# A change to a kernel

A Trainium2 kernel in Tile for eight cores. Each change is traced through the code before it is run; then its result is given, and at the end why.

## The inputs

From the reference program:

~~~python
D_MODEL = 1024
BATCH = 1
SEQ = 512
DEPTH = 1
CHUNK = 64
MIX_WIDTH = D_MODEL
A_HEADS = 8
A_KV_HEADS = 2
A_HEAD_DIM = 64
A_WIDTH = A_HEADS * A_HEAD_DIM
WINDOW = 128
WINDOW_CHUNKS = max(1, round(WINDOW / CHUNK))
B_HEADS = 4
B_KEY_DIM = 128
B_VAL_DIM = 128
B_WIDTH = B_HEADS * B_VAL_DIM
ROPE_BASE = 10000.0
GN_EPS = 1e-5
REL_BUCKETS = 32
REL_MAX_DIST = 128
N_GROUPS = 4
EXPERTS_PER_GROUP = 4
N_EXPERTS = N_GROUPS * EXPERTS_PER_GROUP
TOP_K_IN_GROUP = 2
D_EXPERT = 512
RMS_EPS = 1e-6
IN_SPLITS = [A_WIDTH, A_KV_HEADS * A_HEAD_DIM, A_KV_HEADS * A_HEAD_DIM,
             B_HEADS * B_KEY_DIM, B_HEADS * B_KEY_DIM, B_WIDTH, B_WIDTH]
IN_COLS = sum(IN_SPLITS)
kernel_name = "hymba_swa_sink_retention_hier_moe"
_drawn_inputs = setup_float32
def setup_float32(seed: int = 0) -> dict:
    key = jax.random.key(0)
    ks = jax.random.split(key, 17)
    f = jnp.float32
    nrm = lambda k, shape, s: jax.random.normal(k, shape, f) * s
    return {
        "x": nrm(ks[0], (BATCH, SEQ, D_MODEL), 1.0),
        "norm1_g": 1.0 + nrm(ks[1], (DEPTH, D_MODEL), 0.01),
        "w_in": nrm(ks[2], (DEPTH, D_MODEL, IN_COLS), D_MODEL ** -0.5),
        "attn_sinks": nrm(ks[3], (DEPTH, A_HEADS), 0.5),
        "rel_bias": nrm(ks[4], (REL_BUCKETS, A_HEADS), 0.5),
        "ret_gn_g": 1.0 + nrm(ks[5], (DEPTH, B_WIDTH), 0.01),
        "w_out": nrm(ks[6], (DEPTH, MIX_WIDTH, D_MODEL), MIX_WIDTH ** -0.5),
        "norm2_g": 1.0 + nrm(ks[7], (DEPTH, D_MODEL), 0.01),
        "router_group_w": nrm(ks[8], (DEPTH, D_MODEL, N_GROUPS), D_MODEL ** -0.5),
        "router_group_b": nrm(ks[9], (DEPTH, N_GROUPS), 0.01),
        "router_expert_w": nrm(ks[10], (DEPTH, D_MODEL, N_EXPERTS), D_MODEL ** -0.5),
        "router_expert_b": nrm(ks[11], (DEPTH, N_EXPERTS), 0.01),
        "w_gate": nrm(ks[12], (DEPTH, N_EXPERTS, D_MODEL, D_EXPERT), D_MODEL ** -0.5),
        "w_up": nrm(ks[13], (DEPTH, N_EXPERTS, D_MODEL, D_EXPERT), D_MODEL ** -0.5),
        "w_down": nrm(ks[14], (DEPTH, N_EXPERTS, D_EXPERT, D_MODEL), D_EXPERT ** -0.5),
        "final_norm_g": 1.0 + nrm(ks[15], (D_MODEL,), 0.01),
    }
def setup_float32(seed=0):
    import zlib
    import numpy as np
    out = dict(_drawn_inputs(seed))
    spreads = {}
    factors = {'norm1_g': 3.044,
     'attn_sinks': 64.0,
     'ret_gn_g': 5.344,
     'norm2_g': 4.455,
     'router_group_b': 36.768,
     'router_expert_b': 16.765,
     'final_norm_g': 32.846}
    for name, (base, spread) in spreads.items():
        noise = np.random.default_rng([zlib.crc32(name.encode()), seed]).standard_normal(out[name].shape)
        drawn = base * np.exp(spread * noise) if base else spread * noise
        out[name] = __import__('jax').numpy.asarray(drawn.astype(out[name].dtype))
    for name, factor in factors.items():
        out[name] = (out[name] * factor).astype(out[name].dtype)
    return out
def setup_inputs():
    return {k: jnp.asarray(v).astype(jnp.bfloat16) for k, v in setup_float32(0).items()}
~~~

## The kernel

This version passes the check below. Lines that stand in the diff are not repeated here, as marked.

~~~python
import math
import numpy as np
from concourse import mybir
import concourse.bass as bass
F32 = mybir.dt.float32
BF = mybir.dt.bfloat16
I32 = mybir.dt.int32
ALU = mybir.AluOpType
# ... lines 9 to 14 stand in the diff
        "w_gate": (None, CORES, None, None),
        "w_up": (None, CORES, None, None),
        "w_down": (None, CORES, None, None),
    }
def _bucket(rel):
    n = np.abs(rel)
    large = 8 + (
        np.log(np.maximum(n, 1).astype(np.float32) / np.float32(8))
        / np.float32(math.log(16))
        * np.float32(8)
    ).astype(np.int32)
    large = np.minimum(large, 15)
    return np.where(rel > 0, 16, 0) + np.where(n < 8, n, large)
def _tables():
    import ml_dtypes
    bf = ml_dtypes.bfloat16
    t = {}
    inv = (10000.0 ** (-np.arange(64, dtype=np.float32) / np.float32(64))).astype(np.float32)
    ang = (np.arange(512, dtype=np.float32)[:, None] * inv[None]).astype(np.float32)
    cos, sin = np.cos(ang.astype(np.float64)), np.sin(ang.astype(np.float64))
    rot = np.concatenate([cos, -sin, sin], axis=1).astype(np.float32)
    t["rot"] = np.ascontiguousarray(rot.reshape(4, 128, 192).transpose(1, 0, 2))
    m = np.arange(128)[:, None]
    n = np.arange(512)[None, :]
    dec = np.zeros((4, 128, 512), np.float64)
    for h in range(4):
        g = 1.0 - 2.0 ** (-5.0 - h)
        ok = (m // 64) <= (n // 64)
        dec[h] = np.where(ok, g ** np.abs(n - m), 0.0) * 128.0**-0.5
    t["dec"] = dec.astype(np.float32)
    rel = np.arange(-191, 128)
    t["onehot"] = (np.arange(32)[:, None] == _bucket(rel)[None, :]).astype(bf)
    q = np.arange(128)[:, None]
    col = np.arange(192)[None, :]
    jw = col - 64 * (q // 64)
    t["amask"] = np.where((jw >= 0) & (jw < 128), 0.0, -1e30).astype(np.float32)
    p = np.arange(128)
    c32 = np.zeros((128, 256), np.float32)
# ... lines 53 to 60 stand in the diff
    for a in range(4):
        for b in range(16):
            cb[np.arange(8) * 16 + b, 512 + a * 64 + a * 16 + b] = 1.0
    t["cb"] = cb.astype(bf)
    return t
def kernel(tc, ins, outs):
    nc = tc.nc
    pid = nc.partition_id()
    T = {k: nc.inline_tensor(v, name="tab_" + k) for k, v in _tables().items()}
    scr = nc.dram_tensor("bias_scratch", [128 * 319], F32, kind="Internal")
    x = ins["x"][0]
    w_in = ins["w_in"][0]
    out = outs[0][0]
    V, S, P, PE = nc.vector, nc.scalar, nc.gpsimd, nc.tensor
    from contextlib import ExitStack
# ... lines 76 to 94 stand in the diff
            (512 + 64 * (pid // 4), 320, 64),
# ... lines 96 to 121 stand in the diff
        g2b = T1([128, 8], BF, "g2b")
        P.dma_start(out=g2b[:], in_=ins["norm2_g"][0].rearrange("(k p) -> p k", p=128))
        rwb = T1([128, 8, 20], BF, "rwb")
        P.dma_start(out=rwb[:, :, 0:4], in_=ins["router_group_w"][0].rearrange("(k p) e -> p k e", p=128))
        P.dma_start(out=rwb[:, :, 4:20], in_=ins["router_expert_w"][0].rearrange("(k p) e -> p k e", p=128))
        rbb = T1([64, 20], BF, "rbb")
        P.dma_start(out=rbb[:, 0:4], in_=ins["router_group_b"][0:1, :].partition_broadcast(64))
# ... lines 129 to 137 stand in the diff
        for e in range(2):
# ... lines 139 to 157 stand in the diff
        P.tensor_tensor(rw[:], rwb[:], g2[:].unsqueeze(2).to_broadcast([128, 8, 20]), ALU.mult)
        rbias = T1([64, 20], F32, "rbias")
# ... lines 160 to 299 stand in the diff
        mh = T1([128, 4, 128], BF, "mh")
# ... lines 301 to 318 stand in the diff
        lg_ps = ps.tile([64, 20], F32, name="lgps", tag="a")
        for d in range(8):
# ... lines 321 to 335 stand in the diff
        S.activation(eg[:], lg[:, 0:4], ACT.Exp, bias=rt[:, 3:4], accum_out=rt[:, 4:5])
        pen = T1([64, 4], F32, "pen")
        V.tensor_scalar(pen[:], lg[:, 0:4], rt[:, 2:3], -1e30, ALU.is_lt, ALU.mult)
        em = T1([64, 16], F32, "em")
        V.tensor_tensor(
            em[:].rearrange("p (g e) -> p g e", g=4), lg[:, 4:20].rearrange("p (g e) -> p g e", g=4),
            pen[:].unsqueeze(2).to_broadcast([64, 4, 4]), ALU.add,
        )
        v8 = T1([64, 8], F32, "v8")
        V.max(v8[:], em[:])
# ... lines 346 to 362 stand in the diff
        V.tensor_scalar(mk[:], cw[:], 0.0, None, ALU.is_gt)
        pos_ps = ps.tile([128, 4, 2], F32, name="posps", tag="a")
        PE.matmul(pos_ps[:], lhsT=cb[:, 128:256], rhs=mk[:], start=True, stop=False)
        for s in range(3):
            n = 3 - s
            PE.matmul(
                pos_ps[:, s + 1 : 4, :], lhsT=cb[:, 256:384], rhs=mk[:, s : s + 1, :].to_broadcast([128, n, 2]), start=False, stop=s == 2
            )
        cnt_ps = ps.tile([128, 2], F32, name="cntps", tag="a")
        for s in range(4):
            PE.matmul(cnt_ps[:], lhsT=cb[:, 256:384], rhs=mk[:, s, :], start=s == 0, stop=s == 3)
        pm = T1([128, 4, 2], F32, "pm")
        V.tensor_scalar(pm[:], mk[:], -4096.0, 4096.0, ALU.mult, ALU.add)
        V.tensor_tensor(pm[:], pm[:], pos_ps[:], ALU.add)
# ... lines 377 to 429 stand in the diff
                            yp[:, h, :], lhsT=ac[:, f, :], rhs=wd[:, e, f, 512 * h : 512 * h + 512], start=f == 0, stop=f == 3
                        )
# ... lines 432 to 478 stand in the diff
~~~

## The check

Each version is built for the chip and then run in the instruction-level simulator with its race detector on. The run must end, and the outputs must be finite and agree with the reference within bounds. A version can fail by a data race, a semaphore race, a deadlock, NaN or inf, wrong values, a read of memory that it has not written, or a refusal by the build. The simulator fills memory that was never written with NaN and refuses most reads of bytes that still belong to an earlier tile. Tile gives a tile its slot at its first write; tiles of one tag take their slots in the order in which the code first writes them, while other ready work may be reordered; a deadlock over slots is found when the kernel is built. The race detector takes semaphore waits and drains, with what follows from them, as order. Queue order serves between TensorE's matmuls and transposes, except in the row-tile case below; on another engine it does not order a compute instruction's write after an earlier compute instruction's read, whatever the distance. It also counts as data races, when nothing orders them, two engines on one PSUM bank and 32-partition quadrant, reads included; two matmuls from different row tiles of one tiling mode into one bank and quadrant; and two Pool instructions in which different Q7 cores both read or both write the same 16 partitions, the cores being counted from each operand's start partition. A wait on an engine's compute instruction covers its earlier compute instructions. Most reads of SBUF or PSUM bytes last written under another tensor's name are refused, padding included.

## Change 1, to the kernel above

~~~diff
--- before.py
+++ after.py
@@ -9,6 +9,7 @@
 ACT = mybir.ActivationFunctionType
 AX = mybir.AxisListType
 CORES = ("core_a", "core_b", "hbm")
+CAP = 96
 G8 = [list(range(8))]
 def input_shard_spec():
     return {
@@ -53,8 +54,8 @@
     c32[:, 0:128] = np.eye(128)
     c32[:, 128:256] = ((p[:, None] % 16 == p[None, :] % 16) & (p[:, None] // 32 == p[None, :] // 32)) / 128.0
     t["c32"] = c32
+    t["ident"] = np.eye(128).astype(bf)
     cb = np.zeros((128, 4 * 128 + 256), np.float32)
-    cb[:, 0:128] = np.eye(128)
     cb[:, 128:256] = p[:, None] < p[None, :]
     cb[:, 256:384] = 1.0
     cb[:, 384:512] = p[None, :]
@@ -76,19 +77,20 @@
     with ExitStack() as es:
         cp = es.enter_context(tc.sbuf_pool(name="cp", bufs=1))
         wp = es.enter_context(tc.sbuf_pool(name="wp", bufs=2))
-        ps = es.enter_context(tc.psum_pool(name="ps", bufs=4))
-        pb = es.enter_context(tc.psum_pool(name="pb", bufs=2))
         def T1(shape, dt, name, tag=None):
             return cp.tile(shape, dt, name=name, tag=tag or name)
+        idb = T1([128, 128], BF, "idb")
         xt = T1([128, 4, 1024], BF, "xt", "s0")
-        for t in range(4):
-            nc.sync.dma_start(out=xt[:, t, :], in_=x[128 * t : 128 * t + 128, :])
-        cb = T1([128, 768], BF, "cb")
-        nc.scalar.dma_start(out=cb[:], in_=T["cb"][:, :])
         g1b = T1([128, 8], BF, "g1b")
+        nc.sync.dma_start(out=xt[:, 0, :], in_=x[0:128, :])
+        nc.sync.dma_start(out=xt[:, 1, :], in_=x[128:256, :])
+        nc.scalar.dma_start(out=idb[:], in_=T["ident"][:, :])
         nc.scalar.dma_start(out=g1b[:], in_=ins["norm1_g"][0].rearrange("(k p) -> p k", p=128))
+        nc.sync.dma_start(out=xt[:, 2, :], in_=x[256:384, :])
+        nc.sync.dma_start(out=xt[:, 3, :], in_=x[384:512, :])
         win = T1([128, 8, 576], BF, "win", "s3")
-        segs = [
+        wv = w_in.rearrange("(k p) c -> p k c", p=128)
+        for src, dst, n in (
             (768 + 128 * (pid // 2), 0, 128),
             (1280 + 128 * (pid // 2), 128, 128),
             (64 * pid, 256, 64),
@@ -96,26 +98,27 @@
             (640 + 64 * (pid // 4), 384, 64),
             (1792 + 64 * pid, 448, 64),
             (2304 + 64 * pid, 512, 64),
-        ]
-        wv = w_in.rearrange("(k p) c -> p k c", p=128)
-        for src, dst, n in segs:
+        ):
             nc.sync.dma_start(out=win[:, :, dst : dst + n], in_=wv[:, :, bass.ds(src, n)])
-        c32 = T1([128, 256], F32, "c32")
-        P.dma_start(out=c32[:], in_=T["c32"][:, :])
         oh = T1([32, 319], BF, "oh")
         P.dma_start(out=oh[:], in_=T["onehot"][:, :])
         rb = T1([32, 1], BF, "rb")
         P.dma_start(out=rb[:], in_=ins["rel_bias"][:, bass.ds(pid, 1)])
+        c32 = T1([128, 256], F32, "c32")
+        nc.sync.dma_start(out=c32[:], in_=T["c32"][:, :])
         rot = T1([128, 4, 192], F32, "rot")
-        P.dma_start(out=rot[:], in_=T["rot"][:, :, :])
-        amask = T1([128, 192], F32, "amask")
-        P.dma_start(out=amask[:], in_=T["amask"][:, :])
+        nc.sync.dma_start(out=rot[:], in_=T["rot"][:, :, :])
         sinkb = T1([128, 1], BF, "sinkb")
         P.dma_start(out=sinkb[:], in_=ins["attn_sinks"][0:1, bass.ds(pid, 1)].partition_broadcast(128))
         gnb = T1([128, 64], BF, "gnb")
         P.dma_start(out=gnb[:], in_=ins["ret_gn_g"][0:1, bass.ds(64 * pid, 64)].partition_broadcast(128))
+        amask = T1([128, 192], F32, "amask")
+        P.dma_start(out=amask[:], in_=T["amask"][:, :])
         dec = T1([128, 512], F32, "dec")
-        P.dma_start(out=dec[:], in_=T["dec"][bass.ds(pid // 2, 1)].rearrange("o m n -> (o m) n"))
+        nc.sync.dma_start(out=dec[:], in_=T["dec"][bass.ds(pid // 2, 1)].rearrange("o m n -> (o m) n"))
+        wo = T1([128, 8, 1024], BF, "wo")
+        nc.sync.dma_start(out=wo[0:64], in_=ins["w_out"][0, 0:512, :].rearrange("(r p) d -> p r d", p=64))
+        nc.sync.dma_start(out=wo[64:128], in_=ins["w_out"][0, 512:1024, :].rearrange("(r p) d -> p r d", p=64))
         xo = T1([64, 1024], BF, "xo")
         for a in range(4):
             P.dma_start(out=xo[16 * a : 16 * a + 16, :], in_=x[bass.ds(128 * a + 16 * pid, 16), :])
@@ -129,9 +132,8 @@
         P.dma_start(out=rbb[:, 4:20], in_=ins["router_expert_b"][0:1, :].partition_broadcast(64))
         gfb = T1([64, 1024], BF, "gfb")
         P.dma_start(out=gfb[:], in_=ins["final_norm_g"].rearrange("(o d) -> o d", o=1).partition_broadcast(64))
-        wo = T1([128, 8, 1024], BF, "wo")
-        nc.sync.dma_start(out=wo[0:64], in_=ins["w_out"][0, 0:512, :].rearrange("(r p) d -> p r d", p=64))
-        nc.sync.dma_start(out=wo[64:128], in_=ins["w_out"][0, 512:1024, :].rearrange("(r p) d -> p r d", p=64))
+        cb = T1([128, 768], BF, "cb")
+        P.dma_start(out=cb[:], in_=T["cb"][:, :])
         wg = T1([128, 2, 8, 512], BF, "wg")
         wu = T1([128, 2, 8, 512], BF, "wu")
         wd = T1([128, 2, 4, 1024], BF, "wd")
@@ -139,19 +141,150 @@
             nc.sync.dma_start(out=wg[:, e], in_=ins["w_gate"][0, e].rearrange("(k p) f -> p k f", p=128))
             nc.sync.dma_start(out=wu[:, e], in_=ins["w_up"][0, e].rearrange("(k p) f -> p k f", p=128))
             nc.sync.dma_start(out=wd[:, e], in_=ins["w_down"][0, e].rearrange("(k p) f -> p k f", p=128))
-        identb = cb[:, 0:128]
+        identb = idb[:]
         ident = c32[:, 0:128]
         mhalf = T1([128, 4], F32, "mhalf")
         V.memset(mhalf[:], -0.5)
         def rsqrt(o, i, eps):
             V.tensor_scalar(o, i, eps, None, ALU.add)
             P.tensor_tensor(o, o, mhalf[0 : o.shape[0], 0 : o.shape[1]], ALU.pow)
+        fp_ctx = tc.psum_pool(name="fp", bufs=6)
+        fp = fp_ctx.__enter__()
+        pj_ctx = tc.psum_pool(name="pjp", bufs=2)
+        pjp = pj_ctx.__enter__()
+        def PS(shape, name, dt=F32):
+            return fp.tile(shape, dt, name=name, tag="a")
         g1 = T1([128, 8], F32, "g1")
         V.tensor_scalar(g1[:], g1b[:], 32.0, None, ALU.mult)
+        xh = T1([128, 8, 512], BF, "xh", "s1")
+        xl = T1([128, 8, 512], BF, "xl", "s2")
+        ssq = T1([128, 4], F32, "ssq")
+        rs1 = T1([128, 4], F32, "rs1")
+        for t in range(2):
+            junk = wp.tile([128, 1024], BF, name="junk")
+            S.activation(junk[:], xt[:, t, :], ACT.Square, accum_out=ssq[:, t : t + 1])
+        for k in range(8):
+            tp = PS([128, 512], "tp", BF)
+            for t in range(4):
+                PE.transpose(tp[:, 128 * t : 128 * t + 128], xt[:, t, 128 * k : 128 * k + 128], identb)
+            S.activation(xh[:, k, :], tp[:], ACT.Copy, scale=g1[:, k : k + 1])
+            V.scalar_tensor_tensor(xl[:, k, :], tp[:], g1[:, k : k + 1], xh[:, k, :], ALU.mult, ALU.subtract)
+        for t in range(2, 4):
+            junk = wp.tile([128, 1024], BF, name="junk")
+            S.activation(junk[:], xt[:, t, :], ACT.Square, accum_out=ssq[:, t : t + 1])
+        for t in range(2):
+            rsqrt(rs1[:, 2 * t : 2 * t + 2], ssq[:, 2 * t : 2 * t + 2], 1024e-6)
+        fps = PS([128, 512], "fps")
+        PE.matmul(fps[:, 0:319], lhsT=rb[:].to_broadcast([32, 128]), rhs=oh[:], start=True, stop=True)
+        fsb = T1([128, 319], F32, "fsb")
+        V.tensor_copy(fsb[:], fps[:, 0:319])
+        P.dma_start(out=scr[:].rearrange("(q c) -> q c", c=319), in_=fsb[:])
+        bias = T1([128, 192], F32, "bias")
+        P.dma_start(out=bias[:], in_=scr[127 : 127 + 128 * 318].rearrange("(q c) -> q c", c=318)[:, 0:192])
+        P.tensor_tensor(bias[:], bias[:], amask[:], ALU.add)
         sink = T1([128, 1], F32, "sink")
         P.tensor_copy(sink[:], sinkb[:])
         gn = T1([128, 64], F32, "gn")
         P.tensor_scalar(gn[:], gnb[:], 0.5, None, ALU.mult)
+        snd = T1([128, 4, 192], F32, "snd")
+        qk = T1([128, 4, 256], F32, "qk", "qk")
+        pa = T1([128, 4, 128], F32, "pa")
+        pr = T1([128, 4, 192], F32, "pr")
+        qT = T1([128, 512], F32, "qT")
+        kT = T1([128, 512], F32, "kT")
+        aqT = T1([64, 512], F32, "aqT")
+        akT = T1([64, 512], F32, "akT")
+        sds, pts, sms = [], [], []
+        def proj(t, c0, c1, name):
+            pj = pjp.tile([128, 512], F32, name=name, tag="pj")
+            for k in range(8):
+                for i, src in enumerate((xh, xl)):
+                    PE.matmul(
+                        pj[:, 0 : c1 - c0], lhsT=src[:, k, 128 * t : 128 * t + 128], rhs=win[:, k, c0:c1],
+                        start=k == 0 and i == 0, stop=k == 7 and i == 1,
+                    )
+            return pj
+        for t in range(4):
+            pj = proj(t, 0, 384, "pjq")
+            r = rs1[:, t : t + 1]
+            S.activation(pa[:, t, :], pj[:, 256:384], ACT.Copy, scale=r)
+            tcs = wp.tile([128, 2, 2, 64], F32, name="tcs")
+            tsn = wp.tile([128, 2, 2, 64], F32, name="tsn")
+            pv = pj[:, 0:256].rearrange("p (g h d) -> p g h d", g=2, h=2)
+            cosb = rot[:, t, 0:64].unsqueeze(1).to_broadcast([128, 4, 64])
+            V.scalar_tensor_tensor(
+                tcs[:].rearrange("p g h d -> p (g h) d"), pj[:, 0:256].rearrange("p (g d) -> p g d", g=4), r, cosb, ALU.mult, ALU.mult
+            )
+            for h in range(2):
+                sb = rot[:, t, 64 + 64 * h : 128 + 64 * h].unsqueeze(1).to_broadcast([128, 2, 64])
+                V.scalar_tensor_tensor(tsn[:, :, h, :], pv[:, :, 1 - h, :], r, sb, ALU.mult, ALU.mult)
+            V.tensor_tensor(
+                qk[:, t, :], tcs[:].rearrange("p g h d -> p (g h d)"), tsn[:].rearrange("p g h d -> p (g h d)"), ALU.add
+            )
+            c = slice(128 * t, 128 * t + 128)
+            tqa = PS([64, 256], "tqa")
+            PE.transpose(tqa[:, 0:128], pa[:, t, 0:64], ident)
+            PE.transpose(tqa[:, 128:256], pa[:, t, 64:128], ident)
+            S.copy(aqT[:, c], tqa[:, 0:128])
+            S.copy(akT[:, c], tqa[:, 128:256])
+            lo = 64 if t == 0 else 0
+            sa = PS([128, 192], "sa")
+            PE.matmul(sa[:, lo:192], lhsT=aqT[:, c], rhs=akT[:, 128 * t - 64 + lo : 128 * t + 128], start=True, stop=True)
+            pt_ = T1([128, 256], F32, f"pt{t}")
+            P.memset(pt_[:, 0:64], 0.0)
+            V.scalar_tensor_tensor(pt_[:, 64 + lo : 256], sa[:, lo:192], 0.125, bias[:, lo:192], ALU.mult, ALU.add)
+            sm = T1([128, 8], F32, f"sm{t}")
+            V.tensor_reduce(sm[:, 0:1], pt_[:, 64 + lo : 256], AX.X, ALU.max)
+            V.tensor_scalar(sm[:, 1:2], sm[:, 0:1], sink[:], -1.0, ALU.max, ALU.mult)
+            S.activation(pt_[:, 64 + lo : 256], pt_[:, 64 + lo : 256], ACT.Exp, bias=sm[:, 1:2], accum_out=sm[:, 2:3])
+            S.activation(sm[:, 3:4], sink[:], ACT.Exp, bias=sm[:, 1:2])
+            V.tensor_tensor(sm[:, 4:5], sm[:, 2:3], sm[:, 3:4], ALU.add)
+            V.reciprocal(sm[:, 5:6], sm[:, 4:5])
+            sms.append(sm)
+            tq = PS([128, 256], "tq")
+            PE.transpose(tq[:, 0:128], qk[:, t, 0:128], ident)
+            PE.transpose(tq[:, 128:256], qk[:, t, 128:256], ident)
+            S.copy(qT[:, c], tq[:, 0:128])
+            V.tensor_copy(kT[:, c], tq[:, 128:256])
+            sp_ = PS([128, 512], "sps")
+            for m in range(t + 1):
+                PE.matmul(
+                    sp_[:, 128 * (t - m) : 128 * (t - m) + 128], lhsT=kT[:, 128 * m : 128 * m + 128], rhs=qT[:, c], start=True, stop=True
+                )
+            sd = T1([128, 128 * (t + 1)], F32, f"sd{t}")
+            V.tensor_tensor(sd[:], sp_[:, 0 : 128 * (t + 1)], dec[:, 0 : 128 * (t + 1)], ALU.mult)
+            sds.append(sd)
+            pT = PS([128, 256], "pT")
+            if t:
+                PE.transpose(pT[:, 0:128], pt_[:, 0:128], ident)
+            PE.transpose(pT[:, 128:256], pt_[:, 128:256], ident)
+            pTs = T1([128, 256], F32, f"pTs{t}")
+            a0 = 0 if t else 128
+            S.copy(pTs[:, a0:256], pT[:, a0:256])
+            pts.append(pTs)
+        for t in range(4):
+            pj = proj(t, 384, 576, "pjv")
+            r = rs1[:, t : t + 1]
+            S.activation(pr[:, t, :], pj[:, 0:192], ACT.Copy, scale=r)
+            th = wp.tile([128, 64], F32, name="th")
+            S.activation(th[:], pr[:, t, 128:192], ACT.Tanh, scale=0.5)
+            P.tensor_scalar(th[:], th[:], 1.0, None, ALU.add)
+            P.tensor_tensor(th[:], th[:], pr[:, t, 128:192], ALU.mult)
+            P.tensor_tensor(snd[:, t, 128:192], th[:], gn[:], ALU.mult)
+            ya = PS([128, 128], "ya")
+            if t:
+                PE.matmul(ya[:, 0:64], lhsT=pts[t][:, 0:128], rhs=pr[:, t - 1, 0:64], start=True, stop=False)
+            PE.matmul(ya[:, 0:64], lhsT=pts[t][:, 128:256], rhs=pr[:, t, 0:64], start=t == 0, stop=True)
+            for m in range(t + 1):
+                PE.matmul(
+                    ya[:, 64:128], lhsT=sds[t][:, 128 * (t - m) : 128 * (t - m) + 128], rhs=pr[:, m, 64:128], start=m == 0, stop=m == t
+                )
+            S.activation(snd[:, t, 0:64], ya[:, 0:64], ACT.Copy, scale=sms[t][:, 5:6])
+            V.tensor_copy(snd[:, t, 64:128], ya[:, 64:128])
+        pj_ctx.__exit__(None, None, None)
+        fp_ctx.__exit__(None, None, None)
+        ps = es.enter_context(tc.psum_pool(name="ps", bufs=4, reuse_waits="tile"))
+        pb = es.enter_context(tc.psum_pool(name="pb", bufs=2, reuse_waits="tile"))
         g2 = T1([128, 8], F32, "g2")
         P.tensor_scalar(g2[:], g2b[:], 32.0, None, ALU.mult)
         rw = T1([128, 8, 20], F32, "rw")
@@ -160,140 +293,38 @@
         P.tensor_copy(rbias[:], rbb[:])
         gf = T1([64, 1024], F32, "gf")
         P.tensor_scalar(gf[:], gfb[:], 32.0, None, ALU.mult)
-        fps = ps.tile([128, 512], F32, name="fps", tag="a")
-        PE.matmul(fps[:, 0:319], lhsT=rb[:].to_broadcast([32, 128]), rhs=oh[:], start=True, stop=True)
-        fsb = T1([128, 319], F32, "fsb")
-        V.tensor_copy(fsb[:], fps[:, 0:319])
-        nc.scalar.dma_start(out=scr[:].rearrange("(q c) -> q c", c=319), in_=fsb[:])
-        bias = T1([128, 192], F32, "bias")
-        nc.scalar.dma_start(out=bias[:], in_=scr[127 : 127 + 128 * 318].rearrange("(q c) -> q c", c=318)[:, 0:192])
-        P.tensor_tensor(bias[:], bias[:], amask[:], ALU.add)
-        xh = T1([128, 8, 512], BF, "xh", "s1")
-        xl = T1([128, 8, 512], BF, "xl", "s2")
-        for k in range(8):
-            tp = ps.tile([128, 512], BF, name="tp", tag="a")
-            for t in range(4):
-                PE.transpose(tp[:, 128 * t : 128 * t + 128], xt[:, t, 128 * k : 128 * k + 128], identb)
-            S.activation(xh[:, k, :], tp[:], ACT.Copy, scale=g1[:, k : k + 1])
-            V.scalar_tensor_tensor(xl[:, k, :], tp[:], g1[:, k : k + 1], xh[:, k, :], ALU.mult, ALU.subtract)
-        ssq = T1([128, 4], F32, "ssq")
-        rs1 = T1([128, 4], F32, "rs1")
-        for t in range(4):
-            junk = wp.tile([128, 1024], BF, name="junk")
-            S.activation(junk[:], xt[:, t, :], ACT.Square, accum_out=ssq[:, t : t + 1])
-        rsqrt(rs1[:], ssq[:], 1024e-6)
-        qk = T1([128, 4, 256], F32, "qk", "qk")
-        pr = T1([128, 4, 320], F32, "pr")
-        qT = T1([128, 512], F32, "qT")
-        kT = T1([128, 512], F32, "kT")
-        aqT = T1([64, 512], F32, "aqT")
-        akT = T1([64, 512], F32, "akT")
-        for t in range(4):
-            pj = pb.tile([128, 2, 512], F32, name="pj")
-            for k in range(8):
-                for i, src in enumerate((xh, xl)):
-                    st, sp = (k == 0 and i == 0), (k == 7 and i == 1)
-                    lw = src[:, k, 128 * t : 128 * t + 128]
-                    PE.matmul(pj[:, 0, 0:256], lhsT=lw, rhs=win[:, k, 0:256], start=st, stop=sp)
-                    PE.matmul(pj[:, 1, 0:320], lhsT=lw, rhs=win[:, k, 256:576], start=st, stop=sp)
-            r = rs1[:, t : t + 1]
-            S.activation(pr[:, t, :], pj[:, 1, 0:320], ACT.Copy, scale=r)
-            tcs = wp.tile([128, 2, 2, 64], F32, name="tcs")
-            tsn = wp.tile([128, 2, 2, 64], F32, name="tsn")
-            pv = pj[:, 0, 0:256].rearrange("p (g h d) -> p g h d", g=2, h=2)
-            cosb = rot[:, t, 0:64].unsqueeze(1).to_broadcast([128, 4, 64])
-            V.scalar_tensor_tensor(
-                tcs[:].rearrange("p g h d -> p (g h) d"), pj[:, 0, 0:256].rearrange("p (g d) -> p g d", g=4), r, cosb, ALU.mult, ALU.mult
-            )
-            for h in range(2):
-                sb = rot[:, t, 64 + 64 * h : 128 + 64 * h].unsqueeze(1).to_broadcast([128, 2, 64])
-                V.scalar_tensor_tensor(tsn[:, :, h, :], pv[:, :, 1 - h, :], r, sb, ALU.mult, ALU.mult)
-            V.tensor_tensor(
-                qk[:, t, :], tcs[:].rearrange("p g h d -> p (g h d)"), tsn[:].rearrange("p g h d -> p (g h d)"), ALU.add
-            )
-            c = slice(128 * t, 128 * t + 128)
-            tq = ps.tile([128, 512], F32, name="tq", tag="a")
-            PE.transpose(tq[:, 0:128], qk[:, t, 0:128], ident)
-            PE.transpose(tq[:, 128:256], qk[:, t, 128:256], ident)
-            PE.transpose(tq[0:64, 256:384], pr[:, t, 0:64], ident)
-            PE.transpose(tq[0:64, 384:512], pr[:, t, 64:128], ident)
-            V.tensor_copy(qT[:, c], tq[:, 0:128])
-            S.copy(kT[:, c], tq[:, 128:256])
-            V.tensor_copy(aqT[:, c], tq[0:64, 256:384])
-            S.copy(akT[:, c], tq[0:64, 384:512])
-        snd = T1([128, 4, 192], F32, "snd")
-        th = T1([128, 4, 64], F32, "th")
-        S.activation(th[:], pr[:, :, 256:320], ACT.Tanh, scale=0.5)
-        V.scalar_tensor_tensor(th[:], th[:], 1.0, pr[:, :, 256:320], ALU.add, ALU.mult)
-        P.tensor_tensor(snd[:, :, 128:192], th[:], gn[:].unsqueeze(1).to_broadcast([128, 4, 64]), ALU.mult)
-        sd = []
-        for m in range(4):
-            n = 512 - 128 * m
-            sp_ = ps.tile([128, 512], F32, name="sps", tag="a")
-            PE.matmul(sp_[:, 0:n], lhsT=kT[:, 128 * m : 128 * m + 128], rhs=qT[:, 128 * m : 512], start=True, stop=True)
-            d = T1([128, n], F32, f"sd{m}")
-            V.tensor_tensor(d[:], sp_[:, 0:n], dec[:, 0:n], ALU.mult)
-            sd.append(d)
-        op_ = ps.tile([128, 4, 64], F32, name="ops", tag="a")
-        for n in range(4):
-            for m in range(n + 1):
-                PE.matmul(
-                    op_[:, n, :], lhsT=sd[m][:, 128 * (n - m) : 128 * (n - m) + 128], rhs=pr[:, m, 192:256], start=m == 0, stop=m == n
-                )
-        S.copy(snd[:, :, 64:128], op_[:])
-        for t in range(4):
-            lo = 64 if t == 0 else 0
-            sa = ps.tile([128, 512], F32, name="sa", tag="a")
-            PE.matmul(
-                sa[:, lo:192], lhsT=aqT[:, 128 * t : 128 * t + 128], rhs=akT[:, 128 * t - 64 + lo : 128 * t + 128], start=True, stop=True
-            )
-            pt_ = wp.tile([128, 256], F32, name="pt_")
-            P.memset(pt_[:, 0:64], 0.0)
-            V.scalar_tensor_tensor(pt_[:, 64 + lo : 256], sa[:, lo:192], 0.125, bias[:, lo:192], ALU.mult, ALU.add)
-            sm = wp.tile([128, 8], F32, name="sm")
-            V.tensor_reduce(sm[:, 0:1], pt_[:, 64 + lo : 256], AX.X, ALU.max)
-            V.tensor_scalar(sm[:, 1:2], sm[:, 0:1], sink[:], -1.0, ALU.max, ALU.mult)
-            S.activation(pt_[:, 64 + lo : 256], pt_[:, 64 + lo : 256], ACT.Exp, bias=sm[:, 1:2], accum_out=sm[:, 2:3])
-            S.activation(sm[:, 3:4], sink[:], ACT.Exp, bias=sm[:, 1:2])
-            V.tensor_tensor(sm[:, 4:5], sm[:, 2:3], sm[:, 3:4], ALU.add)
-            V.reciprocal(sm[:, 5:6], sm[:, 4:5])
-            pT = ps.tile([128, 512], F32, name="pT", tag="a")
-            if t:
-                PE.transpose(pT[:, 0:128], pt_[:, 0:128], ident)
-            PE.transpose(pT[:, 128:256], pt_[:, 128:256], ident)
-            pTs = wp.tile([128, 256], F32, name="pTs")
-            a0 = 0 if t else 128
-            V.tensor_copy(pTs[:, a0:256], pT[:, a0:256])
-            ya = ps.tile([128, 512], F32, name="ya", tag="a")
-            if t:
-                PE.matmul(ya[:, 0:64], lhsT=pTs[:, 0:128], rhs=pr[:, t - 1, 128:192], start=True, stop=False)
-            PE.matmul(ya[:, 0:64], lhsT=pTs[:, 128:256], rhs=pr[:, t, 128:192], start=t == 0, stop=True)
-            S.activation(snd[:, t, 0:64], ya[:, 0:64], ACT.Copy, scale=sm[:, 5:6])
+        def warm(dep, n):
+            w = ps.tile([128, 512], F32, name="warm", tag="a")
+            for _ in range(n):
+                PE.matmul(w[0 : dep.shape[1], :], lhsT=dep, rhs=wo[0 : dep.shape[0], 0, 0:512], start=True, stop=True)
         rcv = T1([128, 4, 192], F32, "rcv")
         with tc.collective(replica_groups=G8, shared_outs=[rcv[:]], sems=1) as cc:
             inc = cc.remote_dma_broadcast_einops(
                 rcv[:], snd[:], remote_sem=cc.sems[0], rearrange="R (S b) a f -> S (R b) a f", sizes={"b": 16}
             )
             cc.wait_inc(cc.sems[0], inc, acquire=[rcv[:]])
+        warm(snd[:, 3, 0:64].bitcast(BF), 6)
         st = T1([128, 4, 2], F32, "st")
         sq = T1([128, 4, 64], F32, "sq")
+        S.activation(sq[:], rcv[:, :, 64:128], ACT.Square)
         V.tensor_reduce(st[:, :, 0:1], rcv[:, :, 64:128], AX.X, ALU.add)
-        S.activation(sq[:], rcv[:, :, 64:128], ACT.Square)
         V.tensor_reduce(st[:, :, 1:2], sq[:], AX.X, ALU.add)
+        warm(rcv[:, 0, 0:64].bitcast(BF), 3)
         gps = ps.tile([128, 8], F32, name="gps", tag="a")
         PE.matmul(gps[:], lhsT=c32[:, 128:256], rhs=st[:].rearrange("p a s -> p (a s)"), start=True, stop=True)
         mu = T1([128, 4], F32, "mu")
         vr = T1([128, 4], F32, "vr")
         gv = gps[:].rearrange("p (a s) -> p a s", s=2)
         V.tensor_copy(mu[:], gv[:, :, 0])
-        V.tensor_tensor(vr[:], mu[:], mu[:], ALU.mult)
-        V.tensor_tensor(vr[:], gv[:, :, 1], vr[:], ALU.subtract)
-        rsqrt(vr[:], vr[:], 1e-5)
+        V.scalar_tensor_tensor(vr[:], mu[:], -1.0, mu[:], ALU.mult, ALU.mult)
+        V.scalar_tensor_tensor(vr[:], vr[:], 1e-5, gv[:, :, 1], ALU.add, ALU.add)
+        P.tensor_tensor(vr[:], vr[:], mhalf[:], ALU.pow)
         mix = T1([128, 4, 128], F32, "mix")
-        P.tensor_copy(mix[:, :, 0:64], rcv[:, :, 0:64])
+        S.copy(mix[:, :, 0:64], rcv[:, :, 0:64])
         V.tensor_tensor(mix[:, :, 64:128], rcv[:, :, 64:128], mu[:].unsqueeze(2).to_broadcast([128, 4, 64]), ALU.subtract)
+        V.tensor_tensor(mix[:, :, 64:128], mix[:, :, 64:128], rcv[:, :, 128:192], ALU.mult)
         V.tensor_tensor(mix[:, :, 64:128], mix[:, :, 64:128], vr[:].unsqueeze(2).to_broadcast([128, 4, 64]), ALU.mult)
-        V.tensor_tensor(mix[:, :, 64:128], mix[:, :, 64:128], rcv[:, :, 128:192], ALU.mult)
+        warm(mu[:, 0:4].bitcast(BF), 8)
         mT = ps.tile([128, 512], F32, name="mT", tag="a")
         for a in range(4):
             PE.transpose(mT[:, 128 * a : 128 * a + 128], mix[:, a, :], ident)
@@ -301,18 +332,20 @@
         ml = T1([128, 4, 128], BF, "ml")
         S.copy(mh[:].rearrange("p a c -> p (a c)"), mT[:])
         V.tensor_tensor(ml[:].rearrange("p a c -> p (a c)"), mT[:], mh[:].rearrange("p a c -> p (a c)"), ALU.subtract)
-        x1p = ps.tile([128, 8, 64], F32, name="x1p", tag="a")
-        for d in range(8):
-            PE.matmul(x1p[:, d, :], lhsT=xo[:, 128 * d : 128 * d + 128], rhs=identb[0:64, 0:64], start=True, stop=False)
-            for rr in range(8):
-                for i, src in enumerate((mh, ml)):
-                    PE.matmul(
-                        x1p[:, d, :].rearrange("p (a b) -> p a b", a=4), lhsT=wo[:, rr, 128 * d : 128 * d + 128],
-                        rhs=src[:, :, 16 * rr : 16 * rr + 16], start=False, stop=rr == 7 and i == 1,
-                    )
         x1T = T1([128, 8, 64], F32, "x1T")
-        S.copy(x1T[:, 0:4], x1p[:, 0:4])
-        V.tensor_copy(x1T[:, 4:8], x1p[:, 4:8])
+        for hf in range(2):
+            x1p = ps.tile([128, 4, 64], F32, name="x1p", tag="a")
+            for dd in range(4):
+                d = 4 * hf + dd
+                PE.matmul(x1p[:, dd, :], lhsT=xo[:, 128 * d : 128 * d + 128], rhs=identb[0:64, 0:64], start=True, stop=False)
+                for rr in range(8):
+                    for i, src in enumerate((mh, ml)):
+                        PE.matmul(
+                            x1p[:, dd, :].rearrange("p (a b) -> p a b", a=4), lhsT=wo[:, rr, 128 * d : 128 * d + 128],
+                            rhs=src[:, :, 16 * rr : 16 * rr + 16], start=False, stop=rr == 7 and i == 1,
+                        )
+            S.copy(x1T[:, 4 * hf : 4 * hf + 2], x1p[:, 0:2])
+            V.tensor_copy(x1T[:, 4 * hf + 2 : 4 * hf + 4], x1p[:, 2:4])
         x1t = pb.tile([64, 1024], F32, name="x1t", tag="pj")
         for d in range(8):
             PE.transpose(x1t[:, 128 * d : 128 * d + 128], x1T[:, d, :], ident)
@@ -321,15 +354,14 @@
             PE.matmul(lg_ps[:], lhsT=x1T[:, d, :], rhs=rw[:, d, :], start=d == 0, stop=d == 7)
         rt = T1([64, 16], F32, "rt")
         junk2 = T1([64, 1024], F32, "junk2", "qk")
-        S.activation(junk2[:], x1t[:], ACT.Square, accum_out=rt[:, 0:1])
-        rsqrt(rt[:, 1:2], rt[:, 0:1], 1024e-6)
+        for hf in range(2):
+            S.activation(junk2[:, 512 * hf : 512 * hf + 512], x1t[:, 512 * hf : 512 * hf + 512], ACT.Square, accum_out=rt[:, 9 + hf : 10 + hf])
+        V.scalar_tensor_tensor(rt[:, 0:1], rt[:, 9:10], 1024e-6, rt[:, 10:11], ALU.add, ALU.add)
+        P.tensor_tensor(rt[:, 1:2], rt[:, 0:1], mhalf[0:64, 0:1], ALU.pow)
         pay = T1([64, 1040], BF, "pay")
-        S.activation(pay[:, 0:512], x1t[:, 0:512], ACT.Copy, scale=rt[:, 1:2])
-        V.tensor_scalar(pay[:, 512:1024], x1t[:, 512:1024], rt[:, 1:2], None, ALU.mult)
-        x1b = T1([64, 1024], BF, "x1b")
-        S.copy(x1b[:], x1t[:])
         lg = T1([64, 20], F32, "lg")
         V.scalar_tensor_tensor(lg[:], lg_ps[:], rt[:, 1:2], rbias[:], ALU.mult, ALU.add)
+        S.activation(pay[:, 0:640], x1t[:, 0:640], ACT.Copy, scale=rt[:, 1:2])
         V.tensor_reduce(rt[:, 2:3], lg[:, 0:4], AX.X, ALU.max)
         V.tensor_scalar(rt[:, 3:4], rt[:, 2:3], -1.0, None, ALU.mult)
         eg = T1([64, 4], F32, "eg")
@@ -346,17 +378,22 @@
         V.tensor_scalar(rt[:, 5:6], v8[:, 0:1], -1.0, None, ALU.mult)
         ex = T1([64, 16], F32, "ex")
         S.activation(ex[:], em[:], ACT.Exp, bias=rt[:, 5:6])
+        V.tensor_scalar(pay[:, 640:1024], x1t[:, 640:1024], rt[:, 1:2], None, ALU.mult)
         exm = T1([64, 16], F32, "exm")
         V.scalar_tensor_tensor(exm[:], em[:], v8[:, 1:2], ex[:], ALU.is_ge, ALU.mult, accum_out=rt[:, 6:7])
         V.tensor_tensor(rt[:, 7:8], rt[:, 6:7], rt[:, 4:5], ALU.mult)
         V.reciprocal(rt[:, 8:9], rt[:, 7:8])
         V.tensor_scalar(pay[:, 1024:1040], exm[:], rt[:, 8:9], None, ALU.mult)
+        x1b = T1([64, 1024], BF, "x1b")
+        S.copy(x1b[:], x1t[:])
         al = T1([128, 4, 1040], BF, "al", "s1")
         with tc.collective(replica_groups=G8, shared_outs=[al[:]], sems=1) as cc:
             inc = cc.remote_dma_broadcast_einops(
                 al[:], pay[:], remote_sem=cc.sems[0], repeat="R (a b) c -> S (R b) a c", sizes={"b": 16}
             )
             cc.wait_inc(cc.sems[0], inc, acquire=[al[:]])
+        warm(lg[:, 0:20].bitcast(BF), 4)
+        warm(pay[:, 896:1024], 12)
         cw = T1([128, 4, 2], BF, "cw")
         V.tensor_copy(cw[:], al[:, :, bass.ds(1024 + 2 * pid, 2)])
         mk = T1([128, 4, 2], BF, "mk")
@@ -377,53 +414,57 @@
         cnt = T1([128, 1], I32, "cnt")
         V.tensor_reduce(cnt[:], cnt_ps[:], AX.X, ALU.max)
         Y = T1([128, 4, 1024], BF, "Y", "s0")
-        def moe(b, pool, first):
-            sel = pool.tile([128, 4, 2, 128], BF, name="sel")
-            for s in range(4):
-                for e in range(2):
-                    if b == 0:
-                        V.tensor_scalar(sel[:, s, e, :], cb[:, 384:512], pm[:, s, e : e + 1], None, ALU.is_equal)
-                    else:
-                        V.tensor_scalar(sel[:, s, e, :], cb[:, 384:512], 128.0 * b, pm[:, s, e : e + 1], ALU.add, ALU.is_equal)
-            hg = pool.tile([128, 8, 256], BF, name="hg")
-            for d in range(0, 8, 2):
-                hp = ps.tile([128, 2, 256], F32, name="hp", tag="a")
-                for j in range(2):
-                    for s in range(4):
-                        PE.matmul(
-                            hp[:, j, :], lhsT=al[:, s, 128 * (d + j) : 128 * (d + j) + 128],
-                            rhs=sel[:, s].rearrange("p e j -> p (e j)"), start=s == 0, stop=s == 3,
-                        )
-                S.activation(hg[:, d, :], hp[:, 0, :], ACT.Copy, scale=g2[:, d : d + 1])
-                V.tensor_scalar(hg[:, d + 1, :], hp[:, 1, :], g2[:, d + 1 : d + 2], None, ALU.mult)
-            ws_ps = ps.tile([128, 2], F32, name="wsps", tag="a")
+        def moe(base, C, pool, first):
+            sel = pool.tile([128, 4, 2, C], BF, name="sel")
+            hg = pool.tile([128, 2, 8, C], BF, name="hg")
+            sc = pool.tile([C, 2, 4, 128], BF, name="sc")
+            ys = pool.tile([C, 2, 1024], BF, name="ys")
             for e in range(2):
                 for s in range(4):
-                    PE.matmul(ws_ps[:, e : e + 1], lhsT=sel[:, s, e, :], rhs=cw[:, s, e : e + 1], start=s == 0, stop=s == 3)
-            ws = pool.tile([128, 2], F32, name="ws")
-            V.tensor_copy(ws[:], ws_ps[:])
-            scp = ps.tile([128, 2, 4, 128], BF, name="scp", tag="a")
+                    eng = V if e == 0 else P
+                    if base == 0:
+                        eng.tensor_scalar(sel[:, s, e, :], cb[:, 384 : 384 + C], pm[:, s, e : e + 1], None, ALU.is_equal)
+                    else:
+                        eng.tensor_scalar(sel[:, s, e, :], cb[:, 384 : 384 + C], float(base), pm[:, s, e : e + 1], ALU.add, ALU.is_equal)
             for e in range(2):
-                for s in range(4):
-                    PE.transpose(scp[:, e, s, :], sel[:, s, e, :], identb)
-            sc = pool.tile([128, 2, 4, 128], BF, name="sc")
-            for e in range(2):
-                V.tensor_scalar(sc[:, e], scp[:, e], ws[:, e : e + 1], None, ALU.mult)
-            ys = pool.tile([128, 2, 1024], BF, name="ys")
-            for e in range(2):
+                for d in range(0, 8, 4):
+                    hp = ps.tile([128, 4, C], F32, name="hp", tag="a")
+                    for j in range(4):
+                        for s in range(4):
+                            PE.matmul(
+                                hp[:, j, :], lhsT=al[:, s, 128 * (d + j) : 128 * (d + j) + 128], rhs=sel[:, s, e, :], start=s == 0, stop=s == 3
+                            )
+                    for j in range(4):
+                        if j % 2:
+                            S.activation(hg[:, e, d + j, :], hp[:, j, :], ACT.Copy, scale=g2[:, d + j : d + j + 1])
+                        else:
+                            V.tensor_scalar(hg[:, e, d + j, :], hp[:, j, :], g2[:, d + j : d + j + 1], None, ALU.mult)
                 gu = pb.tile([128, 2, 4, 128], F32, name="gu", tag="pj")
                 for f in range(4):
                     for i, w in enumerate((wg, wu)):
                         for k in range(8):
                             PE.matmul(
-                                gu[:, i, f, :], lhsT=w[:, e, k, 128 * f : 128 * f + 128], rhs=hg[:, k, 128 * e : 128 * e + 128],
+                                gu[:, i, f, 0:C], lhsT=w[:, e, k, 128 * f : 128 * f + 128], rhs=hg[:, e, k, :],
                                 start=k == 0, stop=k == 7,
                             )
-                sg = pool.tile([128, 4, 128], BF, name="sg")
-                S.activation(sg[:], gu[:, 0], ACT.Silu)
-                ac = pool.tile([128, 4, 128], BF, name="ac")
-                V.tensor_tensor(ac[:], gu[:, 1], sg[:], ALU.mult)
-                yp = pb.tile([128, 2, 512], F32, name="yp", tag="pj")
+                sg = pool.tile([128, 4, C], BF, name="sg")
+                S.activation(sg[:], gu[:, 0, :, 0:C], ACT.Silu)
+                ac = pool.tile([128, 4, C], BF, name="ac")
+                V.tensor_tensor(ac[:], gu[:, 1, :, 0:C], sg[:], ALU.mult)
+                if e == 0:
+                    ws_ps = ps.tile([C, 2], F32, name="wsps", tag="a")
+                    for e2 in range(2):
+                        for s in range(4):
+                            PE.matmul(ws_ps[:, e2 : e2 + 1], lhsT=sel[:, s, e2, :], rhs=cw[:, s, e2 : e2 + 1], start=s == 0, stop=s == 3)
+                    ws = pool.tile([C, 2], F32, name="ws")
+                    V.tensor_copy(ws[:], ws_ps[:])
+                    scp = ps.tile([C, 2, 4, 128], BF, name="scp", tag="a")
+                    for e2 in range(2):
+                        for s in range(4):
+                            PE.transpose(scp[:, e2, s, :], sel[:, s, e2, :], identb)
+                    for e2 in range(2):
+                        V.tensor_scalar(sc[:, e2], scp[:, e2], ws[:, e2 : e2 + 1], None, ALU.mult)
+                yp = pb.tile([C, 2, 512], F32, name="yp", tag="pj")
                 for h in range(2):
                     for f in range(4):
                         PE.matmul(
@@ -432,47 +473,55 @@
                 S.copy(ys[:, e, 0:512], yp[:, 0, :])
                 V.tensor_copy(ys[:, e, 512:1024], yp[:, 1, :])
             for s in range(4):
-                yo = pb.tile([128, 2, 512], F32, name="yo", tag="pj")
                 for h in range(2):
+                    hs = slice(512 * h, 512 * h + 512)
+                    yo = ps.tile([128, 512], F32, name="yo", tag="a")
                     for e in range(2):
-                        PE.matmul(
-                            yo[:, h, :], lhsT=sc[:, e, s, :], rhs=ys[:, e, 512 * h : 512 * h + 512], start=e == 0, stop=e == 1
-                        )
-                if first:
-                    S.copy(Y[:, s, 0:512], yo[:, 0, :])
-                    V.tensor_copy(Y[:, s, 512:1024], yo[:, 1, :])
-                else:
-                    V.tensor_tensor(Y[:, s, :], yo[:].rearrange("p h c -> p (h c)"), Y[:, s, :], ALU.add)
+                        PE.matmul(yo[:], lhsT=sc[:, e, s, :], rhs=ys[:, e, hs], start=e == 0, stop=e == 1)
+                    if not first:
+                        V.tensor_tensor(Y[:, s, hs], yo[:], Y[:, s, hs], ALU.add)
+                    elif h:
+                        S.copy(Y[:, s, hs], yo[:])
+                    else:
+                        V.tensor_copy(Y[:, s, hs], yo[:])
         mp = es.enter_context(tc.sbuf_pool(name="mp", bufs=1))
-        moe(0, mp, True)
+        moe(0, CAP, mp, True)
         nmax = nc.values_load(cnt[0:1, 0:1], min_val=0, max_val=512)
-        with tc.If(nmax > 128):
-            for b in range(1, 4):
-                moe(b, mp, False)
+        with tc.If(nmax > CAP):
+            b = CAP
+            while b < 512:
+                moe(b, min(128, 512 - b), mp, False)
+                b += 128
+        warm(Y[:, 0, 0:128], 2)
+        warm(Y[:, 3, 0:128], 8)
         yr = T1([128, 4, 1024], BF, "yr", "s2")
         with tc.collective(replica_groups=G8, shared_outs=[yr[:]], sems=1) as cc:
             inc = cc.remote_dma_broadcast_einops(
                 yr[:], Y[:], remote_sem=cc.sems[0], rearrange="R (S b) a c -> S (R b) a c", sizes={"b": 16}
             )
             cc.wait_inc(cc.sems[0], inc, acquire=[yr[:]])
+        fr = T1([64, 4], F32, "fr")
+        ob = T1([64, 2, 512], BF, "ob")
+        oa = T1([128, 2, 4, 512], BF, "oa", "s3")
+        junk3 = T1([64, 1024], F32, "junk3", "qk")
         zp = pb.tile([64, 2, 512], F32, name="zp", tag="pj")
         for h in range(2):
             hs = slice(512 * h, 512 * h + 512)
             PE.matmul(zp[:, h, :], lhsT=identb[0:64, 0:64], rhs=x1b[:, hs], start=True, stop=False)
             for a in range(4):
                 PE.matmul(zp[:, h, :], lhsT=cb[:, 512 + 64 * a : 576 + 64 * a], rhs=yr[:, a, hs], start=False, stop=a == 3)
-        zz = zp[:].rearrange("p h c -> p (h c)")
-        fr = T1([64, 2], F32, "fr")
-        junk3 = T1([64, 1024], F32, "junk3", "qk")
-        S.activation(junk3[:], zz, ACT.Square, accum_out=fr[:, 0:1])
-        rsqrt(fr[:, 1:2], fr[:, 0:1], 1024e-6)
-        ob = T1([64, 1024], BF, "ob")
-        V.scalar_tensor_tensor(ob[:], zz, fr[:, 1:2], gf[:], ALU.mult, ALU.mult)
-        oa = T1([128, 4, 1024], BF, "oa", "s3")
-        with tc.collective(replica_groups=G8, shared_outs=[oa[:]], sems=1) as cc:
-            inc = cc.remote_dma_broadcast_einops(
-                oa[:], ob[:], remote_sem=cc.sems[0], repeat="R (a b) c -> S (R b) a c", sizes={"b": 16}
-            )
-            cc.wait_inc(cc.sems[0], inc, acquire=[oa[:]])
-        for a in range(4):
-            nc.sync.dma_start(out=out[128 * a : 128 * a + 128, :], in_=oa[:, a, :])
+            S.activation(junk3[:, hs], zp[:, h, :], ACT.Square, accum_out=fr[:, h : h + 1])
+        V.scalar_tensor_tensor(fr[:, 2:3], fr[:, 0:1], 1024e-6, fr[:, 1:2], ALU.add, ALU.add)
+        P.tensor_tensor(fr[:, 3:4], fr[:, 2:3], mhalf[0:64, 0:1], ALU.pow)
+        for h in range(2):
+            V.scalar_tensor_tensor(ob[:, h], zp[:, h, :], fr[:, 3:4], gf[:, 512 * h : 512 * h + 512], ALU.mult, ALU.mult)
+        with tc.collective(replica_groups=G8, shared_outs=[oa[:]], sems=2) as cc:
+            for h in range(2):
+                inc = cc.remote_dma_broadcast_einops(
+                    oa[:, h], ob[:, h], remote_sem=cc.sems[h], repeat="R (a b) c -> S (R b) a c", sizes={"b": 16}
+                )
+            for h in range(2):
+                cc.wait_inc(cc.sems[h], inc, acquire=[oa[:, h]])
+        ov = out.rearrange("(a p) d -> p a d", p=128)
+        for h in range(2):
+            nc.sync.dma_start(out=ov[:, :, 512 * h : 512 * h + 512], in_=oa[:, h])
~~~

### Trace

1. Hunks in order.
 - `CAP = 96`; table `ident` added and the identity columns of `cb` dropped.
 - Loads reordered: `idb` is new, and `wo`, `cb`, `c32`, `rot`, `dec` change queue or place.
 - Pools `fp` (6 bufs) and `pjp` (2) open for the front end, then `ps` (4) and `pb` (2) open with `reuse_waits="tile"`.
 - Front end rewritten per `t`: `pa`, `pr`, `tqa`, `sa`, `pt{t}`, `sps`, `sd{t}`, `pT`, `ya`.
 - `warm` matmuls added. Group-norm variance and the RMS sums are refactored.
 - `x1p` is split in two, and `pay` is split at 640.
 - `moe(base, C, pool, first)` uses 96 slots first and then a loop in the `If`.
 - Final norm and last collective are split in halves, with `sems=2`.

2. Identity. Is `cb[:, 0:128]` still read as an identity? `identb = idb[:]` replaces it. The printed reads of `cb` are 128:256, 256:384, 384:384+C and 512+64a, all still filled. `idb` is loaded from `T["ident"]` under its own name. Closed.

3. PSUM space. `fp`: 6 tiles of at most 2 KiB is 6 banks. `pjp`: [128,512] F32 is 2 banks, so 8 in all. Both exit, in LIFO order, before `ps` (4 banks) and `pb` (2 × 2 banks) open, again 8. `hp` with C=128 is 4·128·4 = 2048 B; `scp` is 2·4·128·2 = 2048 B. Fits.

4. SBUF. Weights `wg`,`wu`,`wd`,`wo` take 65536 B. Tags s0–s3 take about 33.9 KB, per-`t` tiles `pt`,`pTs`,`sd` 13.3 KB, projections and payloads about 24 KB, tables about 11 KB, router and final tiles about 21 KB, `mp` about 15 KB and `wp` about 9 KB. The sum is near 195 KB against about 208 KiB usable. Not close to the limit.

5. Column mapping. `win` 0:256 is retention q and k, 256:384 attention q and k, 384:448 attention v, 448:512 retention v, 512:576 gate. `pa` takes `pj[:, 256:384]`. `proj(t, 384, 576)` gives `pr` 0:64 v, 64:128 retention v, 128:192 gate. The uses `pr[:, t, 0:64]`, `pr[:, m, 64:128]` and `pr[:, t, 128:192]` agree.

6. Attention, t=0: lo=64, `sa[:, 64:192]` uses `akT` 0:128. `pt_` is written at 128:256, `pT[:, 0:128]` is skipped, and a0=128 reads only what was written. t=1: lo=0, `akT` 64:256 comes from both trips, `pt_` 0:64 is memset and 64:256 is computed. t=3: `akT` 320:512. No unwritten byte is read.

7. Retention. For t=2, m=0 the block is 256:384 of `sps`, multiplied by `dec[:, 256:384]`, whose column minus row is the query–key distance. Then `sds[2][:, 256:384]` meets `pr[:, 0, 64:128]`. For t=3, m=3 the block is 0:128. This equals the old `sd[m]` indexing.

8. Groups in one bank. `ya` holds two groups, and the second's start clears the first's bits. The first group is written to its stop before the second begins, and Tile keeps queue order between TensorE instructions on one bank. Per the Trainium skill's PSUM page, only bits and not data are cleared, so finished sums stay. `x1p`, `hp`, `gu` and `ws_ps` also finish each group first. The Scalar and Vector reads of one bank (`ya`, `hp`, `x1p`) are serialized by Tile's bank tracking.

9. Slot deadlock in `fp`: the order is eight `tp`, `fps`, then `tqa`, `sa`, `tq`, `sps`, `pT` per t, then `ya`. Each tile's readers need only earlier tiles (`sa` needs `bias`, which needs `fps`). In `pb` the order is `x1t`, `gu`, `yp`, `gu`, `yp`, then the `gu` and `yp` of the `If`, then `zp`. `x1t` is released by the `x1b` copy, which precedes `gu`. No cycle.

10. DRAM `scr`: both DMAs moved from the scalar queue to Pool. A queue does not order a DMA's read after an earlier DMA's write. The read of 127 onward overlaps what the first DMA writes through the same `scr` tensor, so Tile's RAW tracking supplies the wait. The last index is 127+128·318−1 = 40830, below 40832. Closed.

11. `warm` operands. `snd[:, 3, 0:64].bitcast(BF)` is [128,128], `mu` gives [128,8], `lg` gives [64,40] with `wo[0:64]`. Output is at most 128 partitions by 512 F32, one bank. All row tiles start at row 0, so no two row tiles collide. All sources were written earlier, and `rcv` after `wait_inc`. Could NaN enter? The low half of a float32 read as bf16 has exponent 255 about once in 256, so the 8192 low halves of `snd` yield some 32 NaN or inf patterns, and the `warm` tile takes NaN sums.

12. Does that NaN travel? `w` is never read. The next tenant of its slot begins with a start=True matmul or a transpose, which overwrite, and each region read afterwards was written that way. No output sees it. What remains is whether the simulator objects to a non-finite value in an unread PSUM tile; the printed lines and the check's wording do not settle it. This stays an open risk.

13. Group norm and RMS. `vr` = −mu², then (vr+1e-5)+E[x²] is variance plus eps. `rt[:, 0:1]` = rt9 + 1024e-6 + rt10, and `rt` has 16 columns with 9 and 10 otherwise unused. `fr` has the same form in 4 columns. The `pow` has SBUF operands on Pool, and `mhalf` is sliced to shape. The `gv` operand is the only PSUM input. Good.

14. `moe`. Base 0 covers positions 0..95. The `If` runs when the maximum count exceeds 96, with b = 96, 224, 352, 480 and C = 128, 128, 128, 32, ending at 512. Unrouted tokens have `pm` of at least 4096 and match nothing. The rows 0..127 and the sums up to 511 are exact in the Vector engine's fp32 compute. Every tile is written in full before use: `sel` e=0 by Vector and e=1 by Pool in disjoint bytes, all from partition 0; `sc` and `ys` over C partitions, and `yo` contracts over C. `Y` is written when `first` and added to otherwise. Pool reads `cb` and `pm`, both in SBUF, so it never touches PSUM.

15. Shared tags. `al` on s1 follows `xh`, `yr` on s2 follows `xl`, `oa` on s3 follows `win`, `Y` on s0 follows `xt`; the earlier tiles' last reads all lie in the front end. `shared_outs` names each receiver. `junk2` and `junk3` follow `qk` in code order.

16. Last collective. Two broadcasts use `cc.sems[0]` and `cc.sems[1]`, each waited separately with the equal `inc`. Each wait acquires `oa[:, h]`, which the final DMA then reads into `ov[:, :, 512h:512h+512]`, shape [128,4,512] on both sides. No semaphore is shared.

17. `reuse_waits="tile"` is an argument whose handling is not printed; no verdict rests on it.

18. Weighing: every rewritten index, group and slot closes. The riskiest new access is the bitcast read in `warm`; its NaN is confined because `w` is never read and later tenants overwrite. The forecast is a pass, with NaN on the way as the chief alternative.

Verdict before the run: it passes the check (chance of passing: 66 in 100).

### Result

The version produced NaN or inf.

~~~text
concourse.bass_interp.WorkerFailure: Worker process crashed during simulation: 1 (exit code 1), 2 (exit code 1), 3 (exit code 1), 4 (exit code 1), 5 (exit code 1), 6 (exit code 1), 7 (exit code 1), 8 (exit code 1)
Worker 1 raised bass_rust.NonfiniteError: the PE array's copy of I-640's weights has 32 nan elements, 0.1953125%
(The other workers' errors are in this exception's `raised`, and on stderr.)
~~~

## Trying a fix

Step 11 found it: `snd[:, 3, 0:64].bitcast(BF)` gives 16384 weights, and 32 NaN is the message's 0.1953125%. I-640 is likely the first `warm`. The `rcv`, `mu` and `lg` calls slip alike. Weights need only finite high halves, which keep each dependence and the bf16 matmul.

~~~diff
--- before.py
+++ after.py
@@ -294,4 +294,6 @@
         gf = T1([64, 1024], F32, "gf")
         P.tensor_scalar(gf[:], gfb[:], 32.0, None, ALU.mult)
+        def high(ap):
+            return ap.bitcast(BF).rearrange("p (c w) -> p c w", w=2)[:, :, 1]
         def warm(dep, n):
             w = ps.tile([128, 512], F32, name="warm", tag="a")
@@ -304,5 +306,5 @@
             )
             cc.wait_inc(cc.sems[0], inc, acquire=[rcv[:]])
-        warm(snd[:, 3, 0:64].bitcast(BF), 6)
+        warm(high(snd[:, 3, 0:64]), 6)
         st = T1([128, 4, 2], F32, "st")
         sq = T1([128, 4, 64], F32, "sq")
@@ -310,5 +312,5 @@
         V.tensor_reduce(st[:, :, 0:1], rcv[:, :, 64:128], AX.X, ALU.add)
         V.tensor_reduce(st[:, :, 1:2], sq[:], AX.X, ALU.add)
-        warm(rcv[:, 0, 0:64].bitcast(BF), 3)
+        warm(high(rcv[:, 0, 0:64]), 3)
         gps = ps.tile([128, 8], F32, name="gps", tag="a")
         PE.matmul(gps[:], lhsT=c32[:, 128:256], rhs=st[:].rearrange("p a s -> p (a s)"), start=True, stop=True)
@@ -325,5 +327,5 @@
         V.tensor_tensor(mix[:, :, 64:128], mix[:, :, 64:128], rcv[:, :, 128:192], ALU.mult)
         V.tensor_tensor(mix[:, :, 64:128], mix[:, :, 64:128], vr[:].unsqueeze(2).to_broadcast([128, 4, 64]), ALU.mult)
-        warm(mu[:, 0:4].bitcast(BF), 8)
+        warm(high(mu[:, 0:4]), 8)
         mT = ps.tile([128, 512], F32, name="mT", tag="a")
         for a in range(4):
@@ -393,5 +395,5 @@
             )
             cc.wait_inc(cc.sems[0], inc, acquire=[al[:]])
-        warm(lg[:, 0:20].bitcast(BF), 4)
+        warm(high(lg[:, 0:20]), 4)
         warm(pay[:, 896:1024], 12)
         cw = T1([128, 4, 2], BF, "cw")
~~~

The high half of a finite float32 has its exponent, so no weight is NaN or inf. Widths become 64, 64, 4 and 20, each within the `warm` tile, and no tile or wait is added. The new risk is the view: a step of two elements in `lhsT` after a bitcast and rearrange. A later fault, which the stop at I-640 could hide, weighs about as much. A pass is likely. Chance of passing: 77 in 100.

The patched version passed the check.

The pass confirms that all the weights now loaded are finite, and that nothing behind I-640 fails the check; the patched version was not run on a chip. The patch cures the fault. It gives up half of the weight columns in four `warm` calls, with the matmul counts, the 512-column `rhs` and the dependences kept. The message does not tell the `snd` call from the `rcv` call, which also has 16384 weights. The `rcv`, `mu` and `lg` edits had no run of their own, so their need is not proven. The printed lines show no other place to mend.

## Why change 1 failed

The deciding rule comes from the message: a plain matmul's non-finite stationary weights are refused even if nothing reads the product. The check lists NaN or inf as a failure of its own, beside the demand that the outputs be finite. Before the change there was no `warm`, and the printed matmuls and transposes read each float32 tile as float32.

On a chip only the checker objects: `w` is never read, each later tenant's regions are overwritten by a start=True matmul or a transpose before any read, and the Trainium skill's PSUM page says a `first_mm` matmul overwrites the data (not run).

The trace in hindsight. Step 11 had the cause and even the count. Step 12 then went wrong. It asked only about what lies downstream of the matmul: whether an output sees the NaN, and whether the simulator objects to a non-finite value in an unread PSUM tile, which it left open. That is the wrong place, since the NaN already sits in the weights that the PE loads.

Step 18 repeated the error by treating "its NaN is confined" as a ground for a pass. Steps 11 and 12 also left the other bitcasts uncounted: `rcv` has again 8192 low halves, `mu` 512 (about 2 expected) and `lg` 1280 (about 5), so one lucky tile would likely not have saved the version. The SBUF, PSUM, collective and `moe` steps are not contradicted, since the patched version leaves those lines as they are and passes. One sentence of step 14 is too broad, without effect on the result: "Every tile is written in full before use" does not hold for `gu`, which at C = 96 is written only in columns 0:C of each block, and only those columns are read. No second fault showed.

To carry over. When a change feeds a matmul a float32 tile through `.bitcast(BF)`, and its values are not exact in bf16, treat the low halves as random bf16 and expect one NaN or inf per 256 float32 elements, which is one per 512 of the bf16 elements. Under this checker a dummy matmul needs finite weights even though its result is unread.
